# A change to a kernel

A Trainium2 kernel in Tile. Each change is traced through the code before it is run; then its result is given, and at the end why.

## The inputs

From the reference program:

~~~python
D_MODEL = 1024
BATCH = 1
SEQ = 512
DEPTH = 2
DEC_BATCH = 1
DEC_SEQ = 256
PAST_LEN = 128
HEAD_DIM = 64
A_WIDTH = D_MODEL // 2
A_HEADS = A_WIDTH // HEAD_DIM
B_WIDTH = D_MODEL - A_WIDTH
IN_AB = 3 * A_WIDTH + 3 * B_WIDTH
DILATED_BRANCHES = ((128, 1), (512, 4), (2048, 16))
CONV_WIDTH = 3
ROPE_THETA = 500000.0
ROPE_DIM = HEAD_DIM // 4
RWKV_HEAD = 64
RWKV_HEADS = D_MODEL // RWKV_HEAD
DECAY_LORA = 64
AAA_LORA = 64
GATE_LORA = 128
GN_EPS = 64e-5
N_MEM = 256
CA_HEADS = 4
CA_HEAD_DIM = D_MODEL // CA_HEADS
FF_RAW = -(-8 * D_MODEL // 3)
D_FF = -(-FF_RAW // 256) * 256
N_EVEN = (DEPTH + 1) // 2
N_ODD = DEPTH // 2
RMS_EPS = 1e-6
NEG_INF = -1e30
kernel_name = 'hybrid_dilated_conv_rwkv7_encoder'
~~~

The reference program's inputs, by name, type and shape:

~~~text
x_prompt: float32 [1, 512, 1024]
x_sample: float32 [1, 256, 1024]
mem_prompt: float32 [1, 256, 1024]
mem_sample: float32 [1, 256, 1024]
norm_mix: float32 [2, 1024]
norm_cross: float32 [2, 1024]
norm_mem: float32 [2, 1024]
norm_ffn: float32 [2, 1024]
norm_final: float32 [1024]
ab_w_in: float32 [1, 1024, 3072]
ab_w_out: float32 [1, 1024, 1024]
ab_conv: float32 [1, 3, 512]
rw_mu: float32 [1, 6, 1024]
rw_wr: float32 [1, 1024, 1024]
rw_wk: float32 [1, 1024, 1024]
rw_wv: float32 [1, 1024, 1024]
rw_wo: float32 [1, 1024, 1024]
rw_w0: float32 [1, 2, 1024]
rw_w1: float32 [1, 2, 1024, 64]
rw_w2: float32 [1, 2, 64, 1024]
rw_a0: float32 [1, 2, 1024]
rw_a1: float32 [1, 2, 1024, 64]
rw_a2: float32 [1, 2, 64, 1024]
rw_g1: float32 [1, 1024, 128]
rw_g2: float32 [1, 128, 1024]
rw_kk: float32 [1, 1024]
rw_ka: float32 [1, 1024]
rw_rk: float32 [1, 16, 64]
rw_lnx_w: float32 [1, 1024]
rw_lnx_b: float32 [1, 1024]
ca_wq: float32 [2, 1024, 1024]
ca_wkv: float32 [2, 1024, 2048]
ca_wo: float32 [2, 1024, 1024]
ffn_wgu: float32 [2, 1024, 5632]
ffn_wdown: float32 [2, 2816, 1024]
~~~

## The kernel

This version passes the check below. Parts that the changes do not touch are left out, as marked.

~~~python
from contextlib import ExitStack, contextmanager
import concourse.bass as bass
import concourse.tile as tile
from concourse import mybir
from concourse.masks import make_identity
F32 = mybir.dt.float32
F32R = mybir.dt.float32r
I32 = mybir.dt.int32
AF = mybir.ActivationFunctionType
OP = mybir.AluOpType
AX = mybir.AxisListType
PSUM = bass.MemoryType.PSUM
D = 1024
KT = 8
SP, SS = 512, 256
T = SP + SS
SEQS = ((0, SP), (SP, T))
# ... lines 18 to 20 left out
class Net:
# ... lines 22 to 41 left out
    def dense(self):
        with ExitStack() as c:
# ... lines 44 to 50 left out
            yield
    @contextmanager
    def phase(self, name="ph"):
        with self.tc.tile_pool(name=name, bufs=1, reuse_waits="tile") as p:
            old, self.ph = getattr(self, "ph", None), p
            yield p
            self.ph = old
    def consts(self):
        nc, a = self.nc, self.a
        self.ident = self.cst.tile([128, 128], F32, name="ident")
        make_identity(nc, self.ident)
# ... lines 62 to 77 left out
        for t0 in range(0, n_rows, 128):
            n = min(128, n_rows - t0)
            stage = self.tp.tile([128, 128], F32, name="pstage", bufs=1)
            for i, rr in enumerate(rows):
                if rr is None:
# ... lines 83 to 88 left out
                flat = bass.AP(tensor=f.tensor, offset=f.offset + (lo - i) * 128, ap=[[128, hi - lo], [1, 128]])
                nc.sync.dma_start(stage[lo - t0:hi - t0, :], flat)
            ps = self.psm.tile([128, 128], F32, name="sm")
            nc.tensor.transpose(ps[:, :n], stage[:n, :], self.ident[:n, :n])
# ... lines 93 to 96 left out
    def load_x(self, srcs):
        nc = self.nc
        for src, (s0, s1) in zip(srcs, SEQS):
            for t0 in range(s0, s1, 128):
                st = self.ph.tile([128, D], F32, name="xstage", bufs=3)
                nc.sync.dma_start(st, src[t0 - s0:t0 - s0 + 128, :])
                for h in range(2):
                    ps = self.psm.tile([128, 4, 128], F32, name="sm")
                    for i in range(4):
                        nc.tensor.transpose(ps[:, i, :], st[:, (4 * h + i) * 128:(4 * h + i + 1) * 128], self.ident)
                    for i in range(4):
                        nc.any.tensor_copy(self.x[4 * h + i][:, t0:t0 + 128], ps[:, i, :])
    def rsqrt(self, v, n, eps, scale):
        nc = self.nc
        w = self.tp.tile([128, 16], F32, name="rs_w")
        nc.vector.tensor_scalar(w[:, :n], v, scale, eps, op0=OP.mult, op1=OP.add)
        return self.rsqrt_of(w, n)
    def rsqrt_of(self, w, n):
# ... lines 115 to 118 left out
        nc.vector.tensor_single_scalar(b[:, :n], w[:, :n].bitcast(I32), 1, op=OP.arith_shift_right)
        nc.vector.tensor_scalar(y[:, :n].bitcast(I32), b[:, :n], -1.0, float(0x5f3759df), op0=OP.mult, op1=OP.add)
        for _ in range(4):
            nc.vector.tensor_mul(t[:, :n], y[:, :n], y[:, :n])
            nc.vector.scalar_tensor_tensor(t[:, :n], t[:, :n], -0.5, w[:, :n], op0=OP.mult, op1=OP.mult)
            nc.vector.scalar_tensor_tensor(y[:, :n], t[:, :n], 1.5, y[:, :n], op0=OP.add, op1=OP.mult)
        return y
    def spread(self, y, n):
        nc = self.nc
        bc = self.big("bc").rearrange("p (t c) -> p t c", t=6)
        nc.vector.tensor_copy(bc[:, :n], y[:, :n].unsqueeze(2).to_broadcast([128, n, 128]))
        ps = self.pmm.tile([128, T], F32, name="mm")
        for t in range(n):
            nc.tensor.transpose(ps[:, t * 128:(t + 1) * 128], bc[:, t, :], self.ident)
        r = self.nrm.tile([128, T], F32, name="rstd", bufs=2)
        nc.scalar.copy(r[:, :n * 128], ps[:, :n * 128])
# ... lines 135 to 137 left out
        ps = self.psm.tile([128, 8], F32, name="sm")
# ... lines 139 to 142 left out
    def split(self, src, g=None, n=T, tag="xs", bufs=16):
# ... lines 144 to 147 left out
        if g is None:
            nc.scalar.copy(hi[:, :n], src)
            nc.vector.tensor_sub(lo[:, :n], src, hi[:, :n].bitcast(F32))
        else:
            nc.scalar.activation(hi[:, :n], src, AF.Copy, scale=g)
            nc.vector.scalar_tensor_tensor(lo[:, :n], src, g, hi[:, :n].bitcast(F32), op0=OP.mult, op1=OP.subtract)
        return hi[:, :n], lo[:, :n]
    def norm_in(self, name, l):
        nc = self.nc
        out, acc = [], None
        for m in range(KT):
            out.append(self.split(self.x[m], self.p(name, l, m)))
            sq = self.big("sq")
            if acc is None:
# ... lines 162 to 167 left out
    def wcols(self, w, r0, nk, c0, n):
# ... lines 169 to 171 left out
        for g0 in range(c0, c0 + n, W):
            g = min(W, c0 + n - g0)
            raw = self.wp.tile([128, nk, W], F32, name="wraw", bufs=2)
            nc.sync.dma_start(raw[:, :, :g], w[r0:r0 + nk * 128, g0:g0 + g].rearrange("(k p) c -> p k c", p=128))
            yield from self.wsplit(raw, nk, g, cw)
    def wsplit(self, raw, nk, g, cw):
        nc = self.nc
        for j in range(0, g, cw):
# ... lines 180 to 182 left out
            nc.scalar.copy(hi[:, :, :m], raw[:, :, j:j + m])
            nc.vector.tensor_sub(lo[:, :, :m], raw[:, :, j:j + m], hi[:, :, :m].bitcast(F32))
            for i in range(0, m, 128):
                yield hi[:, :, i:i + 128], lo[:, :, i:i + 128]
    def mm(self, ps, w, xs, start=True, stop=True, seqs=SEQS):
        nc = self.nc
        hi, lo = w
        n = len(xs)
        for k in range(n):
            xh, xl = xs[k]
            wh, wl = hi[:, k, :], lo[:, k, :]
            for s0, s1 in seqs:
                nc.tensor.matmul(ps[:, s0:s1], lhsT=wh, rhs=xh[:, s0:s1], start=start and k == 0, stop=False)
                nc.tensor.matmul(ps[:, s0:s1], lhsT=wh, rhs=xl[:, s0:s1], start=False, stop=False)
                nc.tensor.matmul(ps[:, s0:s1], lhsT=wl, rhs=xh[:, s0:s1], start=False, stop=stop and k == n - 1)
    def ffn(self, l):
# ... lines 199 to 201 left out
        for h0, h1 in ((0, 8), (8, 16), (16, 22)):
            hid = []
            for j in range(h0, h1, 2):
                wg = self.wcols(gu, 0, 8, j * 128, 256)
                wu = self.wcols(gu, 0, 8, DFF + j * 128, 256)
                for i in range(2):
                    pg = self.pmm.tile([128, T], F32, name="mm")
                    self.mm(pg, next(wg), xs)
                    g = self.big("g")
                    nc.vector.tensor_mul(g, pg, rstd)
                    th = self.big("th")
                    nc.scalar.activation(th, g, AF.Tanh, scale=0.5)
                    pu = self.pmm.tile([128, T], F32, name="mm")
                    self.mm(pu, next(wu), xs)
                    u = self.big("u")
                    nc.vector.scalar_tensor_tensor(u, pu, 0.5, rstd, op0=OP.mult, op1=OP.mult)
                    nc.vector.tensor_mul(u, u, g)
                    nc.vector.scalar_tensor_tensor(u, th, 1.0, u, op0=OP.add, op1=OP.mult)
                    hid.append(self.split(u, tag="hid", bufs=16))
            for m, w in enumerate(self.wcols(dn, h0 * 128, h1 - h0, 0, D)):
                ps = self.pmm.tile([128, T], F32, name="mm")
                self.mm(ps, w, hid)
                nc.vector.tensor_add(self.x[m], self.x[m], ps)
    def mem_kv(self, l):
# ... lines 226 to 228 left out
        for t in range(4):
            st.append(self.mst.tile([128, D], F32, name="mst", bufs=4))
# ... lines 231 to 237 left out
        for m in range(KT):
            ps = self.psm.tile([128, 512], F32, name="sm")
            for t in range(4):
                nc.tensor.transpose(ps[:, t * 128:(t + 1) * 128], st[t][:, m * 128:(m + 1) * 128], self.ident)
            ms.append(self.split(ps, self.p("norm_mem", l, m), 512))
        K = self.kv.tile([128, KT, 512], F32, name="K")
        V = self.kv.tile([128, 4, D], F32, name="V")
        for m, w in enumerate(self.wcols(a["ca_wkv"][l], 0, 8, 0, 2 * D)):
            ps = self.pmm.tile([128, T], F32, name="mm")
            self.mm(ps, w, ms, seqs=((0, 512),))
            if m < KT:
                nc.scalar.copy(K[:, m, :], ps[:, :512])
# ... lines 250 to 252 left out
            nc.scalar.copy(v, ps[:, :512])
            p2 = self.psm.tile([128, 4, 128], F32, name="sm")
            for t in range(4):
                nc.tensor.transpose(p2[:, t, :], v[:, t * 128:(t + 1) * 128], self.ident)
            nc.vector.tensor_copy(V[:, :, m * 128:(m + 1) * 128], p2)
        return K, V
    def ca(self, l, kv):
# ... lines 260 to 263 left out
        for h in range(4):
            q = []
            for i in range(2):
                ps = self.pmm.tile([128, T], F32, name="mm")
                self.mm(ps, next(wq), xs)
                q.append(self.ph.tile([128, T], F32, name="q", bufs=3))
                nc.vector.tensor_mul(q[i], ps, rstd)
            pT = self.ph.tile([128, 2, T], F32, name="pT", bufs=1)
            for t2 in range(3):
# ... lines 273 to 280 left out
                nc.vector.reduce_max(mx, ps, axis=AX.X, negate=True)
# ... lines 282 to 284 left out
                for i in range(2):
                    nc.scalar.activation(p[:, i], ps[:, i], AF.Exp, bias=mx[:, i:i + 1], scale=1.0 / 16,
# ... lines 287 to 291 left out
                for i in range(2):
                    for f in range(2):
                        nc.tensor.transpose(p2[:, f, i, :], p[:, i, f * 128:(f + 1) * 128], self.ident)
                nc.scalar.copy(pT[:, :, t2 * 256:(t2 + 1) * 256], p2.rearrange("p f i t -> p f (i t)"))
            o = []
            for c in range(2):
                ps = self.pmm.tile([128, T], F32, name="mm")
                for s, (s0, s1) in enumerate(SEQS):
                    for f in range(2):
                        nc.tensor.matmul(ps[:, s0:s1], lhsT=V[:, 2 * s + f, (2 * h + c) * 128:(2 * h + c + 1) * 128],
                                         rhs=pT[:, f, s0:s1], start=f == 0, stop=f == 1)
                o.append(self.split(ps, tag="o", bufs=4))
            for m, w in enumerate(self.wcols(a["ca_wo"][l], h * 256, 2, 0, D)):
                ps = self.pmm.tile([128, T], F32, name="mm")
                self.mm(ps, w, o)
                nc.vector.tensor_add(self.x[m], self.x[m], ps)
    def mixer0_tables(self, pool):
# ... lines 309 to 312 left out
        for i in range(2):
            for s0, s1 in SEQS:
                nc.sync.dma_start(self.rot[i][:, s0:s1], a["rot"][i, :, :s1 - s0])
        self.cnt = pool.tile([128, NS], BF, name="cnt")
        self.mask = pool.tile([128, NS], BF, name="mask")
        ph = self.ph
# ... lines 319 to 323 left out
        nc.gpsimd.iota(d, pattern=[[1, NS]], base=-384, channel_multiplier=-1)
        nc.vector.tensor_copy(df, d)
        for i, (win, dil) in enumerate(((128, 1), (512, 4), (2048, 16))):
            nc.vector.tensor_scalar(g, df, float(win // 2), None, op0=OP.is_le)
            nc.vector.tensor_scalar(f, df, float(-(win // 2)), None, op0=OP.is_ge)
            nc.vector.tensor_mul(f, f, g)
            if dil > 1:
                nc.vector.tensor_single_scalar(b, d, dil - 1, op=OP.bitwise_and)
                nc.vector.tensor_copy(g, b)
                nc.vector.tensor_scalar(g, g, 0.0, None, op0=OP.is_equal)
# ... lines 334 to 338 left out
        nc.vector.tensor_scalar(self.mask, self.cnt, 0.0, -1e30, op0=OP.is_equal, op1=OP.mult)
    def mixer0(self):
# ... lines 341 to 345 left out
        def proj(col, scale=1.0, tag="t", bufs=6):
            ps = self.pmm.tile([128, T], F32, name="mm")
            self.mm(ps, next(self.wcols(w_in, 0, 8, col, 128)), xs)
            z = self.big("z") if tag == "t" else self.ph.tile([128, T], F32, name="z", tag=tag, bufs=bufs)
            nc.vector.scalar_tensor_tensor(z, ps, scale, rstd, op0=OP.mult, op1=OP.mult)
# ... lines 351 to 358 left out
        for p in range(4):
# ... lines 360 to 363 left out
            for h in range(2):
                ps = self.psm.tile([128, 3, 128], F32, name="sm")
                for i in range(3):
                    nc.tensor.transpose(ps[:, i, :], v[:, (3 * h + i) * 128:(3 * h + i + 1) * 128], self.ident)
                nc.scalar.copy(V[:, 3 * h:3 * h + 3, :], ps)
            py = self.pmm.tile([128, T], F32, name="mm")
            for h in range(2):
                hs = slice(64 * h, 64 * h + 64)
                pts = [self.ph.tile([128, 4, 512], F32, name="pT0", bufs=1), self.ph.tile([128, 2, 256], F32, name="pT1", bufs=1)]
                for s, (s0, s1) in enumerate(SEQS):
                    n = s1 - s0
                    pT = pts[s]
                    for t in range(n // 128):
                        off = 384 - 128 * t
                        ps = self.psm.tile([128, 512], F32, name="sm")
                        nc.tensor.matmul(ps[:, :n], lhsT=q[hs, s0 + t * 128:s0 + t * 128 + 128], rhs=k[hs, s0:s1],
# ... lines 380 to 382 left out
                        nc.vector.tensor_tensor_reduce(e[:, :n], ps[:, :n], mask[:, off:off + n], -1.0, 3e38,
                                                       OP.add, OP.min, mx)
                        nc.scalar.activation(e[:, :n], e[:, :n], AF.Exp, bias=mx, scale=-1.0)
                        den = self.tp.tile([128, 1], F32, name="den0")
                        nc.vector.tensor_tensor_reduce(e[:, :n], e[:, :n], cnt[:, off:off + n], 1.0, 0.0,
                                                       OP.mult, OP.add, den)
# ... lines 389 to 391 left out
                        for i in range(n // 128):
                            nc.tensor.transpose(p2[:, i, :], e[:, i * 128:(i + 1) * 128], self.ident)
                        nc.scalar.copy(pT[:, :, t * 128:(t + 1) * 128], p2[:, :n // 128])
                    for i in range(n // 128):
                        nc.tensor.matmul(py[hs, s0:s1], lhsT=V[:, s0 // 128 + i, hs], rhs=pT[:, i, :],
                                         start=i == 0, stop=i == n // 128 - 1)
            ya = self.split(py, tag="y", bufs=8)
            cg = proj(2048 + p * 128)
            h = proj(2560 + p * 128)
            U = self.ph.tile([128, T + 4], F32, name="U")
            yb = proj(1536 + p * 128)
            for i, (s0, s1) in enumerate(SEQS):
                o = 1 + 2 * i
                nc.gpsimd.memset(U[:, s0 + o - 1:s0 + o], 0.0)
                nc.gpsimd.memset(U[:, s1 + o:s1 + o + 1], 0.0)
                nc.vector.tensor_mul(U[:, s0 + o:s1 + o], cg[:, s0:s1], h[:, s0:s1])
                nc.vector.tensor_scalar_mul(h[:, s0:s1], U[:, s0 + o:s1 + o], self.cw(1, p))
                nc.vector.scalar_tensor_tensor(h[:, s0:s1], U[:, s0 + o - 1:s1 + o - 1], self.cw(0, p), h[:, s0:s1],
                                               op0=OP.mult, op1=OP.add)
                nc.vector.scalar_tensor_tensor(h[:, s0:s1], U[:, s0 + o + 1:s1 + o + 1], self.cw(2, p), h[:, s0:s1],
                                               op0=OP.mult, op1=OP.add)
            nc.vector.tensor_mul(h, h, yb)
            ybs = self.split(h, tag="y", bufs=8)
            wa = self.wcols(w_out, p * 128, 1, 0, D)
            wb = self.wcols(w_out, 512 + p * 128, 1, 0, D)
            for m in range(KT):
                ps = self.pmm.tile([128, T], F32, name="mm")
                self.mm(ps, next(wa), [ya], stop=False)
                self.mm(ps, next(wb), [ybs], start=False)
                nc.vector.tensor_add(self.x[m], self.x[m], ps)
    def cw(self, j, p):
        c = self.col["ab_conv"] + 4 * j + p
        return self.par[:, c:c + 1]
    def mixer1_tables(self, c):
        nc = self.nc
        v = c.tile([128, 128], F32, name="cmp")
        nc.gpsimd.iota(v, pattern=[[1, 128]], base=0, channel_multiplier=-1, allow_small_or_imprecise_dtypes=True)
        tri = c.tile([128, 2, 128], F32, name="tri")
        for d in range(2):
            for r in range(2):
                for q in range(2):
                    strict = q == d
                    nc.vector.tensor_scalar(tri[64 * r:64 * r + 64, d, 64 * q:64 * q + 64],
                                            v[64 * r:64 * r + 64, 64 * q:64 * q + 64],
                                            float(64 * (q - r) + strict), None, op0=OP.is_ge)
        self.blk = c.tile([128, 128], F32, name="blk")
# ... lines 438 to 451 stand in the diff
        k0 = self.col["rw_ka"]
        self.ka = c.tile([128, 2, 8], F32, name="ka2")
        nc.vector.tensor_scalar(self.ka[:, 0, :], self.par[:, k0:k0 + 8], 0.5, None, op0=OP.mult)
        nc.vector.tensor_scalar(self.ka[:, 1, :], self.par[:, k0:k0 + 8], -0.5, 1.0, op0=OP.mult, op1=OP.add)
        self.half = c.tile([128, 4, 8], F32, name="half")
        for i, nm in enumerate(("rw_w0", "rw_a0")):
            k0 = self.col[nm]
            nc.vector.tensor_scalar(self.half[:, 2 * i:2 * i + 2, :].rearrange("p a b -> p (a b)"),
                                    self.par[:, k0:k0 + 16], 0.5, None, op0=OP.mult)
    def mixer1_proj(self, dram, lora):
        nc, a = self.nc, self.a
        acc = None
        xsave = []
        for m in range(KT):
            sq = self.big("sq")
            xsave.append(dram.tile([128, T], F32, name=f"xsave{m}"))
            nc.sync.dma_start(xsave[m], self.x[m])
            if acc is None:
                acc = self.nrm.tile([128, T], F32, name="acc", bufs=1)
                nc.scalar.activation(acc, self.x[m], AF.Square)
            else:
                nc.scalar.activation(sq, self.x[m], AF.Square)
                nc.vector.tensor_add(acc, acc, sq)
        rstd = self.rstd(acc)
        xn = []
        for m in range(KT):
            z = self.ph.tile([128, T + 4], F32, name=f"xn{m}")
            xn.append(z)
            for i, (s0, s1) in enumerate(SEQS):
                o = 1 + 2 * i
                nc.gpsimd.memset(z[:, s0 + o - 1:s0 + o], 0.0)
                nc.gpsimd.memset(z[:, s1 + o:s1 + o + 1], 0.0)
                n = z[:, s0 + o:s1 + o]
                nc.vector.scalar_tensor_tensor(n, self.x[m][:, s0:s1], self.p("norm_mix", 1, m), rstd[:, s0:s1],
                                               op0=OP.mult, op1=OP.mult)
                xx = self.x[m][:, s0:s1]
                nc.gpsimd.tensor_add(xx, z[:, s0 + o - 1:s1 + o - 1], z[:, s0 + o + 1:s1 + o + 1])
                nc.vector.scalar_tensor_tensor(xx, xx, 0.5, n, op0=OP.mult, op1=OP.subtract)
        def mixed(i):
            out = []
            for m in range(KT):
                t = self.big("xi")
                for j, (s0, s1) in enumerate(SEQS):
                    o = 1 + 2 * j
                    nc.vector.scalar_tensor_tensor(t[:, s0:s1], self.x[m][:, s0:s1], self.p("rw_mu", i, m),
                                                   xn[m][:, s0 + o:s1 + o], op0=OP.mult, op1=OP.add)
                out.append(self.split(t))
            return out
        def first(w, i):
# ... lines 501 to 506 left out
            ps = self.pmm.tile([128, T], F32, name="mm")
            self.mm(ps, next(self.wsplit(raw, KT, 128, 128)), mixed(i))
            return ps
        L = [lora.tile([128, T], F32, name=f"l{n}") for n in "wag"]
        nc.scalar.activation(L[2], first(a["rw_g1"][0], 5), AF.Tanh, scale=0.5)
        nc.vector.tensor_scalar(L[2], L[2], 0.5, 0.5, op0=OP.mult, op1=OP.add)
        nc.scalar.activation(L[0], first(a["rw_w1"][0], 1), AF.Tanh)
        nc.scalar.copy(L[1], first(a["rw_a1"][0], 4))
        rkv = {}
        for n, i, w in (("v", 3, "rw_wv"), ("k", 2, "rw_wk"), ("r", 0, "rw_wr")):
            xs = mixed(i)
            for m, wc in enumerate(self.wcols(a[w][0], 0, 8, 0, D)):
                ps = self.pmm.tile([128, T], F32, name="mm")
                self.mm(ps, wc, xs)
                t = self.big("pt")
                nc.scalar.copy(t, ps)
# ... lines 523 to 525 left out
    def head_rsqrt(self, sq, eps, scale, clamp=None):
        nc = self.nc
        ps = self.pe.tile([128, 6, 2], F32, name="e")
        for t in range(6):
            nc.tensor.matmul(ps[:, t, :], lhsT=sq[:, t * 128:(t + 1) * 128], rhs=self.blk[:, 0:128:64],
                             start=True, stop=True)
        w = self.tp.tile([128, 16], F32, name="rs_w")
        f = ps.rearrange("p t h -> p (t h)")
        if clamp is None:
            nc.vector.tensor_scalar(w[:, :12], f, scale, eps, op0=OP.mult, op1=OP.add)
        else:
            nc.vector.tensor_scalar(w[:, :12], f, clamp, None, op0=OP.max)
        y = self.rsqrt_of(w, 12)
        bc = self.big("bc2").rearrange("p (t h c) -> p t h c", t=6, h=2)
        nc.gpsimd.tensor_copy(bc, y[:, :12].rearrange("p (t h) -> p t h", h=2).unsqueeze(3).to_broadcast([128, 6, 2, 64]))
        for i in range(2):
            out = self.pe.tile([128, 384], F32, name="e")
            for t in range(3):
                nc.tensor.transpose(out[:, t * 128:(t + 1) * 128], bc[:, 3 * i + t].rearrange("p h c -> p (h c)"), self.ident)
            yield slice(384 * i, 384 * i + 384), out
    def mixer1_scan(self, L, rkv, zs, bvs):
        nc, a, ph = self.nc, self.a, self.ph
        KAPPA = 0.6065306597126334
        NC_ = 12
        self.bigs = ph, 7
        t6 = self.big
        c12 = lambda t: t.rearrange("p (c t) -> p c t", c=NC_)
        flat = lambda t: t.rearrange("p a t -> p (a t)")
        lohi = [slice(0, 64), slice(64, 128)]
        halves = [slice(0, 384), slice(384, 768)]
# ... lines 556 to 562 stand in the diff
        nc.vector.memset(X, 0.0)
        bank = lambda: self.pe.tile([128, 512], F32, name="e")
        def wide(lhsT, rhs):
            for c in halves:
                ps = self.pe.tile([128, 384], F32, name="e")
                nc.tensor.matmul(ps, lhsT=lhsT, rhs=rhs[:, c], start=True, stop=True)
                yield c, ps
        def prep(p, o):
            io = {}
            for n in ("k", "r", "v"):
                io[n] = ph.tile([128, T], F32, name="io" + n, bufs=1)
                nc.sync.dma_start(io[n], rkv[n, p])
            k, r, v = io["k"], io["r"], io["v"]
            w2 = ph.tile([128, 2, 128], F32, name="w2r", bufs=2)
            cs = slice(128 * p, 128 * p + 128)
            for i, n in enumerate(("rw_w2", "rw_a2")):
                for d in range(2):
                    nc.sync.dma_start(w2[64 * d:64 * d + 64, i, :], a[n][0, d][:, cs])
            kk = t6("kk")
            nc.scalar.activation(kk, k, AF.Copy, scale=self.p("rw_kk", 0, p))
# ... lines 583 to 589 stand in the diff
            ks = None
            def second(i, d):
                rows = lohi[d]
                th = t6("th")
                for c, ps in wide(w2[rows, i, :], L[i][rows]):
                    to = th[:, ::-1][:, c] if d else th[:, c]
                    src = ps
                    if d:
                        to = th[:, T - c.stop:T - c.start][:, ::-1]
                    nc.scalar.activation(to, src, AF.Tanh, scale=0.5, bias=self.half[:, 2 * i + d, p:p + 1])
                return th
            for d in range(2):
                rv = (lambda t: t[:, ::-1]) if d else (lambda t: t)
                sg = second(0, d)
                nc.scalar.activation(sg, sg, AF.Copy, scale=0.5, bias=0.5)
                cu = t6("cu")
                nc.vector.tensor_tensor_scan(cu, self.head0.rearrange("p c t -> p (c t)"), sg, 0.0, OP.mult, OP.add)
                yield
                E = ph.tile([128, NC_ * 65], F32, name="E", tag="t", bufs=7).rearrange("p (c t) -> p c t", c=NC_)
                nc.gpsimd.memset(E[:, :, 0:1], 1.0)
                nc.scalar.activation(E[:, :, 1:65], c12(cu), AF.Exp, scale=-KAPPA)
                Ei = cu
                nc.scalar.activation(Ei, cu, AF.Exp, scale=KAPPA)
                nc.gpsimd.tensor_copy(dec[:, d, :], E[:, :, 64])
                if d == 0:
                    nkk = kk
                    for c, rn in self.head_rsqrt(sq, 0.0, 1.0, 1e-24):
# ... lines 617 to 627 stand in the diff
                nc.vector.scalar_tensor_tensor(ka, th, 1.0, rv(nkk), op0=OP.add, op1=OP.mult)
                nc.vector.scalar_tensor_tensor(bk[:, :, d, :], c12(ka), -0.5, c12(Ei), op0=OP.mult, op1=OP.mult)
                nc.scalar.activation(th, th, AF.Identity, scale=self.ka[:, 0, p:p + 1], bias=self.ka[:, 1, p:p + 1])
                yield
                nc.gpsimd.tensor_mul(th, th, rv(k))
                nc.vector.tensor_mul(bk[:, :, 1 - d, :], c12(th), c12(Ei))
                if d == 0:
                    ks = th
                else:
                    nc.gpsimd.tensor_add(ks, ks, th[:, ::-1])
                BK.append(bk)
                yield
            nc.gpsimd.tensor_mul(ks, ks, r)
            rk = self.tp.tile([128, 128], F32, name="rk")
            nc.vector.tensor_scalar_mul(rk, self.blk, self.p("rw_rk", 0, p))
            bv = t6("bv")
            for c, ps in wide(rk, ks):
# ... lines 645 to 670 stand in the diff
            nc.vector.transpose(ln, XL.rearrange("p u i -> p i u"))
            tmp = ph.tile([128, 256], F32, name="lt2", bufs=1)
            yield
            for j in range(1, 31):
                n = 31 - j
                m = tmp[:, :n * j].rearrange("p (i c) -> p i c", c=j)
                nc.vector.tensor_mul(m, ln[:, j + 1:, j:j + 1].to_broadcast([128, n, j]), ln[:, j:j + 1, 0:j].to_broadcast([128, n, j]))
                nc.vector.tensor_add(ln[:, j + 1:, 0:j], ln[:, j + 1:, 0:j], m)
                if j % 2:
                    yield
            nc.vector.memset(ln.rearrange("p i j -> p (i j)")[:, 0:1024:33], 1.0)
            X1 = o["X1"] = ph.tile([128, 32, 32], F32, name="X1", bufs=1)
            nc.vector.transpose(XL.rearrange("p u i -> p i u"), ln)
# ... lines 684 to 690 stand in the diff
            Y = ln[:, 0:24, :]
            for hf in range(2):
                ps = self.pe.tile([128, 12, 32], F32, name="e")
# ... lines 694 to 700 stand in the diff
                    nc.scalar.copy(Y[quart(d, 1), 12 * hf:12 * hf + 12], ps[quart(d, 1)])
                yield
            for hf in range(2):
                ps = self.pe.tile([128, 12, 32], F32, name="e")
                for u in range(12):
                    for d in range(2):
                        nc.tensor.matmul(ps[quart(d, 0), u, :], lhsT=Y[quart(d, 1), 12 * hf + u, :],
                                         rhs=XL[quart(d, 1), 12 * hf + u, :], start=True, stop=True,
                                         tile_position=(64 * d + 32, 64 * d))
                for d in range(2):
# ... lines 711 to 826 stand in the diff
            nc.sync.dma_start(bv, bvs[p])
            g2 = ph.tile([128, 128], F32, name="g2", bufs=2)
            nc.sync.dma_start(g2, a["rw_g2"][0][:, 128 * p:128 * p + 128])
            for c, ps in wide(self.blk, y):
                nc.vector.scalar_tensor_tensor(y[:, c], ps, -1.0 / 64, y[:, c], op0=OP.mult, op1=OP.add)
            sq = t6("ysq")
            nc.scalar.activation(sq, y, AF.Square)
            yield
            for c, rn in self.head_rsqrt(sq, 64e-5, 1.0 / 64):
                nc.vector.tensor_mul(y[:, c], y[:, c], rn)
            nc.scalar.activation(y, y, AF.Identity, scale=self.p("rw_lnx_w", 0, p), bias=self.p("rw_lnx_b", 0, p))
            nc.gpsimd.tensor_add(y, y, bv)
            yield
            for c, ps in wide(g2, L[2]):
                nc.vector.tensor_mul(y[:, c], y[:, c], ps)
            nc.sync.dma_start(zs[p], y)
            yield
        st = [{} for _ in range(KT)]
        weave(prep(0, st[0]))
        weave(inverse(0, st[0]))
        weave(merge(0, st[0]), prep(1, st[1]))
        for p in range(KT):
            more = [inverse(p + 1, st[p + 1])] if p + 1 < KT else []
            weave(scan(p, st[p]), *more)
            more = [merge(p + 1, st[p + 1])] if p + 1 < KT else []
            if p + 2 < KT:
                more.append(prep(p + 2, st[p + 2]))
            weave(tail(p, st[p]), *more)
    def mixer1_out(self, xsave, zs):
        nc = self.nc
        z = []
        for m in range(KT):
            t = self.big("zt")
            nc.sync.dma_start(t, zs[m])
            z.append(self.split(t))
        for m in range(KT):
            nc.sync.dma_start(self.x[m], xsave[m])
        for m, w in enumerate(self.wcols(self.a["rw_wo"][0], 0, 8, 0, D)):
            ps = self.pmm.tile([128, T], F32, name="mm")
            self.mm(ps, w, z)
            nc.vector.tensor_add(self.x[m], self.x[m], ps)
    def mixer1(self):
        tc = self.tc
        with tc.tile_pool(name="spill", bufs=1, space=bass.MemoryType.DRAM) as dram:
            zs = [dram.tile([128, T], F32, name=f"zs{m}") for m in range(KT)]
            bvs = [dram.tile([128, T], F32, name=f"bvs{m}") for m in range(KT)]
            with tc.tile_pool(name="lora", bufs=1) as lora:
                self.mixer1_tables(lora)
                with self.dense(), self.phase():
                    xsave, L, rkv = self.mixer1_proj(dram, lora)
# ... lines 877 to 883 stand in the diff
            with self.dense():
                self.mixer1_out(xsave, zs)
    def final_norm(self):
        nc = self.nc
        acc = self.nrm.tile([128, T], F32, name="acc", bufs=1)
        for m in range(KT):
            if m == 0:
                nc.scalar.activation(acc, self.x[m], AF.Square)
            else:
                sq = self.big("sq")
                nc.scalar.activation(sq, self.x[m], AF.Square)
                nc.vector.tensor_add(acc, acc, sq)
        rstd = self.rstd(acc)
        for m in range(KT):
            nc.vector.scalar_tensor_tensor(self.x[m], self.x[m], self.p("norm_final", 0, m), rstd, op0=OP.mult, op1=OP.mult)
    def store_x(self, outs):
        nc = self.nc
        for out, (s0, s1) in zip(outs, SEQS):
            for t0 in range(s0, s1, 128):
                st = self.ph.tile([128, D], F32, name="xstage", bufs=3)
                for h in range(2):
                    ps = self.psm.tile([128, 4, 128], F32, name="sm")
                    for i in range(4):
                        nc.tensor.transpose(ps[:, i, :], self.x[4 * h + i][:, t0:t0 + 128], self.ident)
                    nc.any.tensor_copy(st[:, h * 512:(h + 1) * 512], ps)
                nc.sync.dma_start(out[t0 - s0:t0 - s0 + 128, :], st)
def weave(*parts):
    parts = list(parts)
    while parts:
        parts = [g for g in parts if next(g, True) is None]
# ... lines 914 to 951 left out
def kernel(**inputs):
# ... lines 953 to 962 left out
    ys = [nc.dram_tensor(f"out_{i}_dram", (1, n, D), F32, kind="ExternalOutput").ap() for i, n in enumerate((SP, SS))]
# ... lines 964 to 967 left out
~~~

## The check

Each version is built for the chip and then run in the instruction-level simulator with its race detector on. The run must end, and the outputs must be finite and agree with the reference within bounds. A version can fail by a data race, a semaphore race, a deadlock, NaN or inf, wrong values, a read of memory that it has not written, or a refusal by the build. The simulator fills memory that was never written with NaN and refuses most reads of bytes that still belong to an earlier tile. Tile gives a tile its slot at its first write; tiles of one tag take their slots in the order in which the code first writes them, while other ready work may be reordered; a deadlock over slots is found when the kernel is built.

## Change 1, to the kernel above

~~~diff
--- before.py
+++ after.py
@@ -438,14 +438,10 @@
         nc.vector.memset(self.blk, 0.0)
         for h in range(2):
             nc.vector.memset(self.blk[64 * h:64 * h + 64, 64 * h:64 * h + 64], 1.0)
-        self.tri_a = c.tile([128, 2, 64], F32, name="tri_a")
-        self.tri_r = c.tile([128, 2, 64], F32, name="tri_r")
-        nc.vector.tensor_copy(self.tri_a[:, 0, :], tri[:, 0, 0:64])
-        nc.vector.tensor_copy(self.tri_a[:, 1, :], tri[:, 1, 64:128])
-        nc.vector.tensor_copy(self.tri_r[:, 0, :], tri[:, 0, 64:128])
-        nc.vector.tensor_copy(self.tri_r[:, 1, ::-1], tri[:, 1, 0:64])
-        self.eye2 = c.tile([128, 64], F32, name="eye2")
-        nc.vector.tensor_add(self.eye2, self.ident[:, 0:64], self.ident[:, 64:128])
+        self.tri = c.tile([128, 2, 128], F32, name="tri2")
+        nc.vector.tensor_copy(self.tri[:, 0, :], tri[:, 0, :])
+        nc.vector.tensor_copy(self.tri[:, 1, 64:128], tri[:, 1, 64:128])
+        nc.vector.tensor_copy(self.tri[:, 1, 0:64][:, ::-1], tri[:, 1, 0:64])
         self.head0 = c.tile([128, 12, 64], mybir.dt.bfloat16, name="head0")
         nc.vector.memset(self.head0, 1.0)
         nc.vector.memset(self.head0[:, :, 0:1], 0.0)
@@ -556,7 +552,6 @@
         quart = lambda d, i: slice(64 * d + 32 * i, 64 * d + 32 * i + 32)
         steps = [(s, s + 4) if s < 8 else (s, s - 8) for s in range(NC_)]
         groups = [(8, 9), (10, 11), (0, 1), (2, 3), (4, 5), (6, 7)]
-        SA, SR = (1, 2), (3, 0)
         X = ph.tile([128, 24, 64], F32, name="Xinv")
         XL = ph.tile([128, 32, 32], F32, name="XL")
         nc.vector.memset(XL, 0.0)
@@ -583,7 +578,7 @@
             sq = t6("kksq")
             nc.scalar.activation(sq, kk, AF.Square)
             yield
-            AR = ph.tile([128, NC_, 4, 64], F32, name="AR", bufs=2)
+            AR = []
             BK = []
             dec = ph.tile([128, 2, NC_], F32, name="dec", bufs=2)
             o.update(AR=AR, BK=BK, dec=dec)
@@ -617,11 +612,11 @@
                         nc.vector.scalar_tensor_tensor(nkk[:, c], kk[:, c], -1.0, rn, op0=OP.mult, op1=OP.mult)
                 yield
                 bk = ph.tile([128, NC_, 2, 64], F32, name=f"bk{d}", bufs=2)
-                for c0, c1, s0 in ((4, 12, 0), (0, 4, 8)) if d else ((0, 12, 0),):
-                    n = slice(s0, s0 + c1 - c0)
-                    nc.gpsimd.tensor_mul(AR[:, n, SA[d], :], c12(rv(nkk))[:, c0:c1], E[:, c0:c1, 0:64])
-                    to = AR[:, n, SR[d], :]
-                    nc.gpsimd.tensor_mul(to[:, :, ::-1] if d else to, c12(rv(r))[:, c0:c1], E[:, c0:c1, 1:65])
+                ar = ph.tile([128, NC_, 2, 64], F32, name=f"ar{d}", bufs=2)
+                AR.append(ar)
+                nc.gpsimd.tensor_mul(ar[:, :, d, :], c12(rv(nkk)), E[:, :, 0:64])
+                to = ar[:, :, 1 - d, :]
+                nc.gpsimd.tensor_mul(to[:, :, ::-1] if d else to, c12(rv(r)), E[:, :, 1:65])
                 th = second(1, d)
                 yield
                 ka = t6("kka")
@@ -645,26 +640,25 @@
                 nc.vector.tensor_mul(bv[:, c], ps, v[:, c])
             nc.sync.dma_start(bvs[p], bv)
             yield
-        def within(o, g, slot, tri, out):
-            for h in range(2):
-                ps = self.pg.tile([128, 2, 2, 64], F32, name=f"g{h}")
-                for j, s in enumerate(g):
-                    for d in range(2):
-                        c = steps[s][d]
-                        nc.tensor.matmul(ps[:, j, d, :], lhsT=flat(o["BK"][d][lohi[h], c]), rhs=o["AR"][lohi[h], s, slot[d], :],
-                                         start=True, stop=True)
-                nc.vector.tensor_mul(out[:, :, h], ps, tri.unsqueeze(1).to_broadcast([128, 2, 2, 64]))
         def inverse(p, o):
-            o["Ga"] = []
+            o["G"] = []
+            AR, BK = o["AR"], o["BK"]
             for i, g in enumerate(groups):
-                ga = ph.tile([128, 2, 2, 2, 64], F32, name="Ga", bufs=12)
-                within(o, g, SA, self.tri_a, ga)
-                o["Ga"].append(ga)
+                gt = ph.tile([128, 2, 2, 2, 128], F32, name="G", bufs=12)
+                for h in range(2):
+                    ps = self.pg.tile([128, 2, 2, 128], F32, name=f"g{h}")
+                    for j, s in enumerate(g):
+                        for d in range(2):
+                            c = steps[s][d]
+                            nc.tensor.matmul(ps[:, j, d, :], lhsT=flat(BK[d][lohi[h], c]), rhs=flat(AR[d][lohi[h], c]),
+                                             start=True, stop=True)
+                    nc.vector.tensor_mul(gt[:, :, h], ps, self.tri.unsqueeze(1).to_broadcast([128, 2, 2, 128]))
+                o["G"].append(gt)
                 for q in range(4):
                     d, f = q // 2, (q % 2) * 32
                     qs = slice(32 * q, 32 * q + 32)
                     nc.scalar.copy(XL[qs, 4 * i:4 * i + 4, :].rearrange("p (s h) i -> p s h i", h=2),
-                                   ga[qs, :, :, d, f:f + 32])
+                                   gt[qs, :, :, d, 64 * d + f:64 * d + f + 32])
                 yield
             ln = ph.tile([128, 32, 32], F32, name="lane", bufs=1)
             o["ln"] = ln
@@ -684,7 +678,7 @@
             nc.vector.transpose(X1.rearrange("p u j -> p j u"), ln.rearrange("p i j -> p j i"))
             yield
         def merge(p, o):
-            ln, X1, Ga = o["ln"], o["X1"], o["Ga"]
+            ln, X1, G = o["ln"], o["X1"], o["G"]
             for q in range(4):
                 qs, f = slice(32 * q, 32 * q + 32), (q % 2) * 32
                 nc.scalar.copy(X[qs, :, f:f + 32], XL[qs, 0:24, :])
@@ -694,7 +688,7 @@
                 for u in range(12):
                     i, j, h = 3 * hf + u // 4, u // 2 % 2, u % 2
                     for d in range(2):
-                        nc.tensor.matmul(ps[quart(d, 1), u, :], lhsT=Ga[i][quart(d, 0), j, h, d, 32:64],
+                        nc.tensor.matmul(ps[quart(d, 1), u, :], lhsT=G[i][quart(d, 0), j, h, d, quart(d, 1)],
                                          rhs=X1[quart(d, 0), 12 * hf + u, :], start=True, stop=True,
                                          tile_position=(64 * d, 64 * d + 32))
                 for d in range(2):
@@ -711,116 +705,97 @@
                     nc.scalar.copy(X[quart(d, 0), 12 * hf:12 * hf + 12, 32:64], ps[quart(d, 0)])
                 yield
         def scan(p, o):
-            AR, BK, dec, Ga = o["AR"], o["BK"], o["dec"], o["Ga"]
+            AR, BK, dec, G = o["AR"], o["BK"], o["dec"], o["G"]
             v2 = ph.tile([128, NC_, 2, 64], F32, name="v2", bufs=1)
             v = v2[:, :, 1, :]
             nc.sync.dma_start(v, c12(rkv["v", p]))
             nc.scalar.copy(v2[:, 0:8, 0, :], v[:, 0:8, :][:, ::-1, ::-1])
             nc.scalar.copy(v2[:, 8:12, 0, :], v[:, 8:12, :][:, ::-1, ::-1])
             y = o["y"] = t6("y")
-            S0 = None
-            ybank = None
-            for i, g in enumerate(groups):
-                ga = Ga[i]
-                s0 = g[0]
-                first, lastg = s0 in (0, 8), s0 in (6, 10)
-                gr = ph.tile([128, 2, 2, 2, 64], F32, name="Gr", bufs=3)
-                within(o, g, SR, self.tri_r, gr)
+            def mm(o, lhsT, rhs, start=False):
+                nc.tensor.matmul(o, lhsT=lhsT, rhs=rhs, start=start, stop=False, skip_group_check=True)
+            def ahead(i):
+                g = groups[i]
                 uv = ph.tile([128, 2, 2, 128], F32, name="uv", bufs=3)
                 ps = self.pe.tile([128, 2, 128], F32, name="e")
                 for j, s in enumerate(g):
                     nc.tensor.transpose(ps[:, j, :], flat(v2[:, s]), self.ident)
                 for d in range(2):
                     nc.scalar.copy(uv[lohi[1 - d], :, d, :], ps[lohi[1 - d]])
-                bt = ph.tile([128, 2, 2, 128], F32, name="BT", bufs=2)
+                bt = ph.tile([128, 2, 2, 128], F32, name="BT", bufs=3)
                 ps = self.pe.tile([128, 2, 2, 128], F32, name="e")
                 for j, s in enumerate(g):
                     for d in range(2):
                         nc.tensor.transpose(ps[:, j, d, :], flat(BK[d][:, steps[s][d]]), self.ident)
                 nc.scalar.copy(bt, ps)
-                yield
-                ps = self.pe.tile([128, 2, 2, 128], F32, name="e")
+                return uv, bt
+            nxt = ahead(0)
+            yield
+            for i, g in enumerate(groups):
+                uv, bt = nxt
+                base = 8 if g[0] >= 8 else 0
                 for j, s in enumerate(g):
-                    nc.tensor.transpose(ps[:, j, 0, :], flat(AR[:, s, 1:3]), self.ident)
-                for j in range(2):
+                    first, last = s in (0, 8), s in (7, 11)
+                    cd = steps[s]
+                    if first:
+                        ybank = self.py.tile([128, 512], F32, name="y")
+                        fresh = [True, True]
+                    C = self.pc.tile([128, 384], F32, name="C")
+                    P, U, Z = C[:, 0:128], C[:, 128:256], C[:, 256:384].rearrange("p (d v) -> p d v", d=2)
                     for h in range(2):
                         for d in range(2):
-                            nc.tensor.matmul(ps[lohi[d], j, 1, lohi[h]], lhsT=ga[lohi[1 - d], j, h, d, :],
-                                             rhs=uv[lohi[1 - d], j, d, lohi[h]], start=True, stop=True)
-                ra = ph.tile([128, 2, 2, 128], F32, name="RA", bufs=2)
-                nc.scalar.copy(ra, ps)
-                yield
-                ps = self.pe.tile([128, 2, 2, 128], F32, name="e")
-                for j in range(2):
+                            mm(P[lohi[d], lohi[h]], G[i][lohi[1 - d], j, h, d, lohi[d]], uv[lohi[1 - d], j, d, lohi[h]], h == 0)
+                    if not first:
+                        for h in range(2):
+                            for d in range(2):
+                                mm(P[lohi[d], lohi[h]], AR[d][lohi[h], cd[d], d, :], S0[lohi[h], d, :])
+                    R = ph.tile([128, 128], F32, name="R", bufs=2)
+                    nc.scalar.copy(R, P)
                     for h in range(2):
                         for d in range(2):
-                            nc.tensor.matmul(ps[lohi[d], j, :, lohi[h]], lhsT=X[lohi[d], 4 * i + 2 * j + h, :],
-                                             rhs=ra[lohi[d], j, :, lohi[h]], start=True, stop=True)
-                xa = ph.tile([128, 2, 128], F32, name="Xa", bufs=2)
-                nc.scalar.copy(xa, ps[:, :, 0, :])
-                for d in range(2):
-                    nc.vector.tensor_copy(uv[lohi[d], :, d, :], ps[lohi[d], :, 1, :])
-                yield
-                tq = []
-                for d in range(2):
-                    ps = self.pe.tile([128, 2, 2, 64], F32, name="e")
-                    for j in range(2):
-                        for h in range(2):
-                            nc.tensor.matmul(ps[lohi[h], 0, j, :], lhsT=xa[lohi[d], j, lohi[h]], rhs=bt[lohi[d], j, d, lohi[h]],
-                                             start=True, stop=True)
-                            nc.tensor.matmul(ps[lohi[h], 1, j, :], lhsT=xa[lohi[d], j, lohi[h]], rhs=gr[lohi[d], j, h, d, :],
-                                             start=True, stop=True)
-                    t = ph.tile([128, 2, 2, 64], F32, name="TQ", bufs=4)
-                    nc.vector.tensor_add(t[:, 0], ps[:, 0], self.eye2.unsqueeze(1).to_broadcast([128, 2, 64]))
-                    nc.vector.tensor_add(t[:, 1], ps[:, 1], AR[:, s0:s0 + 2, SR[d], :])
-                    tq.append(t)
-                yield
-                z = self.pz.tile([128, 2, 2, 64], F32, name="z")
-                if ybank is None:
-                    ybank = self.py.tile([128, 512], F32, name="y")
-                    ynew = [True, True]
-                base = 8 if s0 >= 8 else 0
-                for j, s in enumerate(g):
-                    end = lastg and j == 1
-                    if not end:
+                            mm(U[lohi[d], lohi[h]], X[lohi[d], 4 * i + 2 * j + h, :], R[lohi[d], lohi[h]])
+                    nc.scalar.copy(uv[lohi[0], j, 0, :], U[lohi[0]])
+                    nc.vector.tensor_copy(uv[lohi[1], j, 1, :], U[lohi[1]])
+                    yield
+                    if not last:
                         for d in range(2):
                             for h in range(2):
-                                nc.tensor.matmul(z[lohi[h], j, d, :], lhsT=bt[:, j, d, lohi[h]], rhs=uv[:, j, d, lohi[h]],
-                                                 start=j == 0 and d == 0, stop=False, skip_group_check=True)
+                                mm(Z[lohi[h], d, :], bt[:, j, d, lohi[h]], uv[:, j, d, lohi[h]])
+                        S1 = ph.tile([128, 2, 64], F32, name="S", bufs=3)
+                        if first:
+                            nc.scalar.activation(S1[:, 0, :], Z[:, 0, :], AF.Copy, scale=dec[:, 0, cd[0]:cd[0] + 1])
+                            nc.vector.tensor_scalar_mul(S1[:, 1, :], Z[:, 1, :], dec[:, 1, cd[1]:cd[1] + 1])
+                        else:
+                            for d in range(2):
+                                nc.vector.scalar_tensor_tensor(S1[:, d, :], Z[:, d, :], dec[:, d, cd[d]:cd[d] + 1], Sd[:, d, :],
+                                                               op0=OP.mult, op1=OP.add)
                     for d in range(2):
-                        n = s if d == 0 else 11 - steps[s][1]
+                        n = s if d == 0 else 11 - cd[1]
                         cols = slice(64 * (n - base), 64 * (n - base) + 64)
                         for h in range(2):
-                            nc.tensor.matmul(ybank[lohi[h], cols], lhsT=uv[:, j, d, lohi[h]], rhs=gr[:, j, h, d, :],
-                                             start=ynew[h], stop=False, skip_group_check=True)
-                            ynew[h] = False
-                for j, s in enumerate(g):
-                    end = lastg and j == 1
-                    if first and j == 0:
-                        S0 = None
-                    if S0 is not None:
-                        if not end:
-                            for d in range(2):
-                                for h in range(2):
-                                    nc.tensor.matmul(z[lohi[h], j, d, :], lhsT=tq[d][lohi[h], 0, j, :], rhs=S0[lohi[h], d, :],
-                                                     start=False, stop=False, skip_group_check=True)
+                            mm(ybank[lohi[h], cols], uv[:, j, d, lohi[h]], G[i][:, j, h, d, lohi[1 - d]], fresh[h])
+                            fresh[h] = False
+                    if not first:
                         for d in range(2):
-                            n = s if d == 0 else 11 - steps[s][1]
+                            n = s if d == 0 else 11 - cd[1]
                             cols = slice(64 * (n - base), 64 * (n - base) + 64)
                             for h in range(2):
-                                nc.tensor.matmul(ybank[lohi[h], cols], lhsT=S0[lohi[h], d, :], rhs=tq[d][lohi[h], 1, j, :],
-                                                 start=False, stop=False, skip_group_check=True)
-                    if not end:
-                        S0 = ph.tile([128, 2, 64], F32, name="S", bufs=4)
-                        nc.scalar.activation(S0[:, 0, :], z[:, j, 0, :], AF.Copy, scale=dec[:, 0, steps[s][0]:steps[s][0] + 1])
-                        nc.vector.tensor_scalar_mul(S0[:, 1, :], z[:, j, 1, :], dec[:, 1, steps[s][1]:steps[s][1] + 1])
+                                mm(ybank[lohi[h], cols], S0[lohi[h], d, :], AR[d][lohi[h], cd[d], 1 - d, :])
+                    if not last:
+                        S0 = S1
+                        if s not in (6, 10):
+                            Sd = ph.tile([128, 2, 64], F32, name="Sd", bufs=2)
+                            for d in range(2):
+                                c = steps[s + 1][d]
+                                nc.gpsimd.tensor_mul(Sd[:, d, :], S0[:, d, :], dec[:, d, c:c + 1].to_broadcast([128, 64]))
+                    if j == 0 and i + 1 < len(groups):
+                        nxt = ahead(i + 1)
                     yield
-                if lastg:
-                    if base:
-                        nc.scalar.copy(y[:, 512:768], ybank[:, 0:256])
-                    else:
-                        nc.scalar.copy(y[:, 0:512], ybank)
-                    ybank = None
+                    if last:
+                        if base:
+                            nc.scalar.copy(y[:, 512:768], ybank[:, 0:256])
+                        else:
+                            nc.scalar.copy(y[:, 0:512], ybank)
         def tail(p, o):
             y = o["y"]
             bv = t6("bv2")
@@ -877,7 +852,7 @@
                 self.close_x()
                 with ExitStack() as c:
                     pool = lambda name, bufs: c.enter_context(tc.tile_pool(name=name, bufs=bufs, space=PSUM, reuse_waits="tile"))
-                    self.pe, self.pg, self.pz, self.py = pool("pe", 4), pool("pgp", 1), pool("pz", 1), pool("py", 1)
+                    self.pe, self.pg, self.pc, self.py = pool("pe", 3), pool("pgp", 1), pool("pc", 2), pool("py", 1)
                     with self.phase():
                         self.mixer1_scan(L, rkv, zs, bvs)
                 self.open_x()
~~~

### Trace

1. The diff, hunk by hunk.
- Tables: `tri_a`, `tri_r`, `eye2` give way to `self.tri` [128,2,128].
- `SA, SR` removed.
- `AR` becomes a list of two tiles, tags `ar0`, `ar1`, [128,12,2,64], bufs 2, indexed by chunk.
- `within` removed; `inverse` builds `G` [128,2,2,2,128], bufs 12, through PSUM tags `g0`, `g1` [128,2,2,128].
- `merge` reads `G[i][quart(d,0), j, h, d, quart(d,1)]`.
- `scan` is rewritten per step: PSUM tile `C` [128,384] holds `P`, `U`, `Z`; new `ahead`, `R`, `Sd`; `BT` bufs 3, `S` bufs 3; `Gr`, `RA`, `Xa`, `TQ` removed.
- PSUM pools: `pe` 3, `pgp` 1, `pc` 2, `py` 1.

2. PSUM space. `pe` 3 banks, `g0` and `g1` 2048 B each, `C` 1536 B padded to a bank twice, `y` 1: 8 banks, as before (4+2+1+1). It fits. Each matmul output stays inside one bank.

3. SBUF space per partition. `G` is 12×4096 = 49152 B against 24576 B for `Ga`: +24 KiB. `AR` was 2×12288; now 2 tags × 2 × 6144, equal. Removed: `Gr` 6 KiB, `RA` 4 KiB, `Xa` 2 KiB, `TQ` 4 KiB, one `S` 0.5 KiB. Added: one `BT` 2 KiB, `R` 1 KiB, `Sd` 1 KiB. Net growth is about 11.5 KiB. The printed phase tiles: tag `t` 7×3120 = 21.3 KiB, `X` 6, `XL` 4, `io` 9, `w2r` 2, `dec` 0.2, `ar` 24, `bk` 24, `G` 48, `lane` 4, `X1` 4, `lt2` 1, `v2` 6, `uv` 6, `BT` 6, `R`/`S`/`Sd` 3.5, `g2` 1: about 170 KiB, plus about 14 KiB in `lora`. The remaining pools are left out, so the total cannot be formed.

4. Tables and `G` layout. For d=0, `ar0` holds a at index 0 and r at index 1, so columns 0:64 are a, 64:128 are r; `tri[:,0,:]` matches the old `tri_a[:,0]`, `tri_r[:,0]`. For d=1, r (reversed) is at index 0 and a at index 1; `self.tri[:,1,0:64][:, ::-1]` matches the old reversed `tri_r[:,1]`, and 64:128 the old `tri_a[:,1]`. All of `self.tri` is written. The a part is columns `lohi[d]`, so `64*d+f` in `inverse` and `quart(d,1)` = 64d+32..64d+64 in `merge` equal the old `f` and `32:64`. The old slot map for d=1 sent chunks 4..11 to steps 0..7 and 0..3 to steps 8..11, which is `steps[s][1]`; the new read `AR[d][lohi[h], c]` takes the same chunk. Closed.

5. Written-bits in `C`. The Trainium skill, PSUM — Partial Sum Buffer, states that a start matmul clears the bits of the whole bank on the quadrants it writes. `h == 0` starts d=0 (partitions 0..63) and d=1 (64..127) before any h=1 write; h=1 finds columns 64:128 clear and overwrites. The `S0` terms add. `U` (128:256) and `Z` (256:384) carry no start, find clear bits and overwrite. `ybank` uses `fresh[h]` once per quadrant pair and accumulates after. Values are consistent.

6. Algebra. `P` = G_a·v + a·S0, `U` = X·P, the same as the old X·(G·v) plus (X·a)·S0. `S1` = dec·Z + `Sd`, with `Sd` = dec[next]·S0. First group (8,9): s=8 is first, `S1` from `Z`, `Sd` for step 9. s=9 uses it and builds `Sd` for 10. s=10 uses it and skips, since s=11 is last and forms no `S1`. s=0 restarts, and s=6 skips likewise. The y term uses the `S0` from before `S0 = S1`. Columns: s=8, d=1: cd=0, n=11, 192:256; s=0, d=1: cd=4, n=7, 448:512; s=7, d=1: n=0. Every column of the copied range is written. `uv[lohi[d], j, d]` is written from `U` before the full-partition reads. No wrong value and no unwritten read here.

7. Slots. `uv`, `BT`: group i and i+1 are live, 3 slots. `S`: S0 and S1 live, 3 slots. `G`: 6 tiles of p and 6 of p+1, 12 slots. `C`: released after its `S1` reads. `ahead` uses one `e` tile at a time, and `head_rsqrt` holds one across its yield at most, against 3 slots. No cycle appears in the printed lines.

8. Engines on the `C` bank. `nc.scalar.copy(R, P)`, the two `U` copies and the `Z` reads run on ScalarE and VectorE; Tile orders two different engines on one bank of one tile. The two `U` copies lie in different quadrants anyway. `nc.gpsimd.tensor_mul(Sd...)` touches SBUF only. The `scalar_tensor_tensor` has one PSUM input.

9. TensorE against TensorE: do different row tiles write one bank × quadrant with nothing between them? The Trainium skill, PSUM — Partial Sum Buffer, warns that different row tiles may not access one bank at once, that software must order them, and that such writes, of one tiling mode, into one bank × quadrant raise the collision error. Tile gives two TensorE instructions queue order only. The Trainium skill, TensorE: Matmul & The Clock Gate, states that matmuls in different row groups overlap, starting a few ns apart.
- First loop on `P`: rows `lohi[1-d]`, output partitions `lohi[d]`. Each row tile keeps its own partitions: (h0,d0) rows 64..127 to 0..63, (h0,d1) rows 0..63 to 64..127. Clean.
- Second loop, first reached at s=9: `mm(P[lohi[d], lohi[h]], AR[d][lohi[h], cd[d], d, :], S0[lohi[h], d, :])`. Rows follow h, output partitions follow d. The sequence is (h0,d0) rows 0..63 to partitions 0..63; (h0,d1) rows 0..63 to 64..127; (h1,d0) rows 64..127 to 0..63; (h1,d1) rows 64..127 to 64..127.
- Partitions 0..63 of the `C` bank therefore take writes from rows 0..63 and, two instructions later, from rows 64..127; partitions 64..127 likewise. All four share the inputs `S0`, so no wait falls between them.
- Also (h0,d0) of this loop accumulates from rows 0..63 onto elements that the first loop wrote from rows 64..127.
The removed code kept these apart: in `tq` each d, which chose the rows, had its own `ps` tile, and the `S0` matmuls into `z` had rows and output both `lohi[h]`. `inverse` keeps one tile per h. The new loop drops that separation, and `skip_group_check=True` adds no ordering. This is a PSUM bank conflict.

10. Remaining matmuls. `U` has rows and output both `lohi[d]` and follows the wait on `R`. `Z` uses all 128 rows after the `uv` copies. The `ybank` pattern, full rows then `lohi[h]` rows onto `lohi[h]`, keeps each 64-row tile on its own partitions.

11. Weighing. Indices, written-bits, slots and PSUM space close. SBUF grows by about 11.5 KiB, and a refusal for space is possible but cannot be shown. The unordered writes of two row tiles into one bank × quadrant of `C` are present on every schedule, first at p=0, step s=9. The forecast is a data race in the form of a PSUM bank conflict on `P`.

Verdict before the run: it fails with a data race (chance of passing: 27 in 100).

### Result

The version failed with a data race.

~~~text
PsumBankConflict: PSUM bank conflict (core 0): PE WRITE(C_12139) and the earlier PE WRITE(C_12139) both use PSUM bank 6, partitions 0-31, and nothing orders them: the earlier instruction is PE instruction #7965 and engine PE is only synchronized with PE instructions through #7947. PSUM collision: two Tensor Engine matmuls from different row tiles (stationary operands at SBUF partitions 64 and 0, tiling mode 64x64) write the same PSUM bank quadrant (partitions 0-63 and 0-63) without ordering. The PE array runs different row tiles of one tiling mode concurrently; on trn2 this is NRT error 1004 (PSUM_COLLISION) at 4 or more fp32 columns per matmul and silently wrong sums at 1-2 columns.
Prior Instruction I-12142 :  PE Matmult out=[dt.float32@C_12139_set+64:[[384, 64], [1, 64]]] in=[dt.float32@uv_12034_set+33088:[[512, 64], [1, 64]], dt.float32@G_11618_set+66304:[[1024, 64], [1, 64]]] start_tensor_calc=False stop_tensor_calc=False tile_size=(64, 64) tile_position=(64, 0) 
Current Instruction I-12144 :  PE Matmult wait:S[Activation_49]>=643 out=[dt.float32@C_12139_set:[[384, 64], [1, 64]]] in=[dt.float32@S_12099_set:[[128, 64], [1, 64]], dt.float32@ar0_11558_set+1152:[[1536, 64], [1, 64]]] start_tensor_calc=False stop_tensor_calc=False tile_size=(64, 64) tile_position=(0, 0) 
~~~

## Trying a fix

Step 9 found this fault. I-12142 is the (h=1, d=0) matmul of the `G`/`uv` loop: rows from 64, output at column 64 of C_12139, partitions 0-63. I-12144 is the first `AR`/`S0` matmul, rows from 0, same bank 6. Full-row `S0` matmuls with a block-diagonal right operand remove both clashes.

~~~diff
--- before.py
+++ after.py
@@ -747,8 +747,7 @@
                             mm(P[lohi[d], lohi[h]], G[i][lohi[1 - d], j, h, d, lohi[d]], uv[lohi[1 - d], j, d, lohi[h]], h == 0)
                     if not first:
-                        for h in range(2):
-                            for d in range(2):
-                                mm(P[lohi[d], lohi[h]], AR[d][lohi[h], cd[d], d, :], S0[lohi[h], d, :])
-                    R = ph.tile([128, 128], F32, name="R", bufs=2)
+                        for d in range(2):
+                            mm(P[lohi[d], :], AR[d][:, cd[d], d, :], flat(Sb[:, d]))
+                    R = ph.tile([128, 128], F32, name="R", bufs=1)
                     nc.scalar.copy(R, P)
                     for h in range(2):
@@ -784,6 +783,9 @@
                     if not last:
                         S0 = S1
+                        Sb = ph.tile([128, 2, 2, 64], F32, name="Sb", bufs=1)
+                        nc.vector.tensor_mul(Sb, S0.unsqueeze(2).to_broadcast([128, 2, 2, 64]),
+                                             self.blk.rearrange("p (h v) -> p h v", h=2).unsqueeze(1).to_broadcast([128, 2, 2, 64]))
                         if s not in (6, 10):
-                            Sd = ph.tile([128, 2, 64], F32, name="Sd", bufs=2)
+                            Sd = ph.tile([128, 2, 64], F32, name="Sd", bufs=1)
                             for d in range(2):
                                 c = steps[s + 1][d]
~~~

`Sb` holds each head's state in its own columns and zeros elsewhere, so the 128-row product gives the same sums. It follows the 64-row matmuls in another tiling mode, as `ybank` already does in reverse order. `Sb` adds 1024 B; one slot less of `R` and of `Sd` gives back 1024 B, and each is rewritten only after its last read in code order. The remaining risks are the broadcast views and a second fault hidden behind the first. Chance of passing: 84 in 100.

The patched version passed the check.

The pass confirms that the full-row `Sb` matmuls clear the reported conflict and keep the outputs within bounds; the patched version was not run on a chip. This cures the fault without an added wait between the matmuls. It gives up the second slots of `R` and `Sd`, puts a VectorE multiply between `S0` and the next `P`, and spends half of each 128-row product on zeros. The slot cuts were not tested alone. The printed lines show no other place to mend.

## Why change 1 failed

The rule comes from the message and from the Trainium skill, PSUM — Partial Sum Buffer: row tiles of one tiling mode run concurrently, and software must order their writes into one bank × quadrant. At 64 fp32 columns per matmul, a chip would report error 1004. Before the change, `tq` had its own `ps` for each d, and the `S0` matmuls into `z` had rows and output both `lohi[h]`.

The trace in hindsight. Step 9 decided it, with the right rule, loop and step s=9. It led with the pair inside the `S0` loop, but the message names a pair across the two loops. The "Also" line points there, though the reported partner is (h1,d0) at columns 64:128, not the same elements. The patched version has neither pair.

Step 9 is false in "All four share the inputs `S0`". At s=9, d=0 reads `S0[.., 0, :]`, written by ScalarE, and d=1 reads `S0[.., 1, :]`, written by VectorE. A second wait is likely, but it would not order the reported TensorE pair.

Steps 3 and 7 rested on left-out lines; the failing version was built, which settles space and slots. Step 6's algebra is borne out by the patched version, which keeps it and agrees with the reference within bounds.

To carry over. When several matmuls on fewer than 128 rows write one PSUM bank, list the row tile and output quadrants of each in issue order, across loop boundaries too. Two row tiles of one tiling mode on one bank × quadrant can collide even at disjoint columns, unless the later matmul is ordered after the earlier one's completion.
